# A change to a kernel

A Trainium2 kernel in Tile. Each change is traced through the code before it is run; then its result is given, and at the end why.

## The inputs

From the reference program:

~~~python
D_MODEL = 1024
BATCH = 1
SEQ = 1024
DEPTH = 1
DEC_BATCH = 8
DEC_SEQ = 8
PAST_LEN = 4096
PAGE_SIZE = 128
POOL_WINDOWS = (2, 4, 8, 16)
N_POOL_GROUPS = len(POOL_WINDOWS)
POOL_WIDTH = D_MODEL // 2
POOL_GROUP_DIM = POOL_WIDTH // N_POOL_GROUPS
POOL_STATE = max(POOL_WINDOWS) - 1
ATTN_PATTERNS = ((128, 1), (512, 4), (2048, 16))
N_ATTN_GROUPS = len(ATTN_PATTERNS)
HEAD_DIM = 64
HEADS_PER_GROUP = 4
N_HEADS = N_ATTN_GROUPS * HEADS_PER_GROUP
QKV_WIDTH = N_HEADS * HEAD_DIM
ATTN_OUT_WIDTH = HEADS_PER_GROUP * HEAD_DIM
GATE_WIDTH = D_MODEL
IN_SPLITS = (POOL_WIDTH, POOL_WIDTH + QKV_WIDTH, POOL_WIDTH + 2 * QKV_WIDTH,
             POOL_WIDTH + 3 * QKV_WIDTH, POOL_WIDTH + 3 * QKV_WIDTH + GATE_WIDTH)
IN_WIDTH = POOL_WIDTH + 3 * QKV_WIDTH + 2 * GATE_WIDTH
D_FF = 4 * D_MODEL
QBLOCK = 128
EPS = 1e-6
F32 = jnp.float32
kernel_name = 'gated_pool_dilated_attn_decoder_step'
_drawn_inputs = setup_inputs
def setup_inputs(seed: int = 0) -> dict:
    key = jax.random.key(seed)
    ks = jax.random.split(key, 20)
    nrm = lambda k, shape, sc: jax.random.normal(k, shape, F32) * sc
    return {
        'x_prompt': nrm(ks[0], (BATCH, SEQ, D_MODEL), 1.0),
        'x_sample': nrm(ks[1], (DEC_BATCH, DEC_SEQ, D_MODEL), 1.0),
        'state_pool': nrm(ks[2], (DEPTH, DEC_BATCH, POOL_STATE, POOL_WIDTH), 1.0),
        'cache_kv1': nrm(ks[3], (DEPTH, DEC_BATCH, min(ATTN_PATTERNS[0][0], PAST_LEN), 2, HEADS_PER_GROUP, HEAD_DIM), 1.0),
        'cache_kv2': nrm(ks[4], (DEPTH, DEC_BATCH, min(ATTN_PATTERNS[1][0], PAST_LEN), 2, HEADS_PER_GROUP, HEAD_DIM), 1.0),
        'cache_kv3': nrm(ks[5], (DEPTH, DEC_BATCH, min(ATTN_PATTERNS[2][0], PAST_LEN), 2, HEADS_PER_GROUP, HEAD_DIM), 1.0),
        'ln1': 1.0 + nrm(ks[6], (DEPTH, D_MODEL), 0.02),
        'w_in': nrm(ks[7], (DEPTH, D_MODEL, IN_WIDTH), D_MODEL ** -0.5),
        'q_norm': 1.0 + nrm(ks[8], (DEPTH, N_HEADS, HEAD_DIM), 0.02),
        'k_norm': 1.0 + nrm(ks[9], (DEPTH, N_HEADS, HEAD_DIM), 0.02),
        'pool_lin': nrm(ks[10], (DEPTH, N_POOL_GROUPS, POOL_GROUP_DIM, POOL_GROUP_DIM), POOL_GROUP_DIM ** -0.5),
        'pool_scale': 1.0 + nrm(ks[11], (DEPTH, POOL_WIDTH), 0.02),
        'w_pa': nrm(ks[12], (DEPTH, POOL_WIDTH, D_MODEL), POOL_WIDTH ** -0.5),
        'w_pb': nrm(ks[13], (DEPTH, ATTN_OUT_WIDTH, D_MODEL), ATTN_OUT_WIDTH ** -0.5),
        'w_o': nrm(ks[14], (DEPTH, D_MODEL, D_MODEL), D_MODEL ** -0.5),
        'ln2': 1.0 + nrm(ks[15], (DEPTH, D_MODEL), 0.02),
        'w_up': nrm(ks[16], (DEPTH, D_MODEL, D_FF), D_MODEL ** -0.5),
        'w_down': nrm(ks[17], (DEPTH, D_FF, D_MODEL), D_FF ** -0.5),
    }
def setup_inputs(seed=0):
    import zlib
    import numpy as np
    out = dict(_drawn_inputs(seed))
    spreads = {}
    factors = {'ln1': 2.726, 'q_norm': 8.0, 'k_norm': 3.852, 'pool_scale': 5.874, 'ln2': 9.881}
    for name, (base, spread) in spreads.items():
        noise = np.random.default_rng([zlib.crc32(name.encode()), seed]).standard_normal(out[name].shape)
        drawn = base * np.exp(spread * noise) if base else spread * noise
        out[name] = __import__('jax').numpy.asarray(drawn.astype(out[name].dtype))
    for name, factor in factors.items():
        out[name] = (out[name] * factor).astype(out[name].dtype)
    return out
~~~

## The kernel

This version passes the check below. Parts that the changes do not touch are left out, as marked.

~~~python
from contextlib import ExitStack
import concourse.bass as bass
import concourse.tile as tile
from concourse import mybir
from concourse._compat import with_exitstack
F32 = mybir.dt.float32
F32R = mybir.dt.float32r
AF = mybir.ActivationFunctionType
ALU = mybir.AluOpType
AX = mybir.AxisListType
PSUM = bass.MemoryType.PSUM
DRAM = bass.MemoryType.DRAM
P = 128
D = 1024
SEQ = 1024
NB, NT = 8, 8
TOK = SEQ + NB * NT
KD = D // P
CH = 384
# ... lines 20 to 23 left out
DIL = (1, 4, 16)
HD = 64
KPC = 4
LOWP = -1500
@with_exitstack
def decoder_step(ctx, tc, i, o):
    nc = tc.nc
    v_, s_, g_, t_ = nc.vector, nc.scalar, nc.gpsimd, nc.tensor
    dma = nc.sync.dma_start
# ... lines 33 to 38 stand in the diff
    off = [0]
    def take(n):
# ... lines 41 to 47 stand in the diff
    wqs = cp.tile([P, 6], F32, name="wqs")
    xms = cp.tile([P, 9], F32, name="xms")
# ... lines 50 to 55 left out
    wp = pool("w")
    throttle = []
    def split(dst_hi, dst_lo, src):
        ins = s_.activation(dst_hi, src, AF.Copy)
        v_.tensor_tensor(dst_lo, src, dst_hi.bitcast(F32), op=ALU.subtract)
# ... lines 61 to 69 stand in the diff
            ins = split(wt[:, 0, a:a + 512], wt[:, 1, a:a + 512], raw)
        throttle.append(ins)
        return wt
    def by_k(wt, kb=KD):
# ... lines 74 to 85 left out
    amix_d = [dp.tile([P, 4, 2, CH], F32, name=f"amix_d{c}") for c in range(3)]
    attn_d = [dp.tile([P, 2, 2, CH], F32, name=f"attn_d{c}") for c in range(3)]
    mix_d = [[dp.tile([P, 2, 6 - 4 * j, CH], F32, name=f"mix_d{c}_{j}") for j in range(2)] for c in range(3)]
    rb_d = dp.tile([P, TOK], F32, name="rb_d")
# ... lines 90 to 103 stand in the diff
        return rb
    dma(cols, i["cols"])
    ctx.enter_context(tc.manual_schedule(engines={mybir.EngineType.PE}))
    pb, pb2, psm, psm2 = ExitStack(), ExitStack(), ExitStack(), ExitStack()
    pa, px = ExitStack(), ExitStack()
    sp1 = psm.enter_context(tc.tile_pool(name="smp1", bufs=1, side="right", reuse_waits="tile"))
    xp = pa.enter_context(tc.tile_pool(name="pooling", bufs=1, side="right", reuse_waits="tile"))
    xq = px.enter_context(tc.tile_pool(name="xp", bufs=1, reuse_waits="tile"))
    ps = px.enter_context(tc.tile_pool(name="ps_a", bufs=1, space=PSUM))
    rb_s = xp.tile([P, TOK], F32, name="rb_s")
# ... lines 114 to 120 stand in the diff
    def split_x(c, k):
        c0, n = CHUNKS[c]
        hi, lo = (act[s][k][:, c0:c0 + n] for s in range(2))
        s_.activation(hi, xs[c, k], AF.Copy, scale=ln1[:, k:k + 1])
        v_.scalar_tensor_tensor(lo, xs[c, k], ln1[:, k:k + 1], hi.bitcast(F32), op0=ALU.mult, op1=ALU.subtract)
    def first(j):
# ... lines 127 to 129 left out
    L = 15 + SEQ
    LS = L + NB * 23
    exts = {}
    def pool_input(ja, wt, c, hooks=(None, None)):
# ... lines 134 to 140 left out
    def pool_evac(ja, c, pts):
        c0, n = CHUNKS[c]
        for m in range(2):
            ext = exts[2 * ja + m]
            npr = min(n, SEQ - c0)
            s_.copy(ext[:, 15 + c0:15 + c0 + npr], pts[m][:, :npr])
            if npr < n:
# ... lines 148 to 154 stand in the diff
    dma(cst, i["consts"])
    lin = xp.tile([P, 4, P], F32, name="lin")
    dma(lin, i["lin"])
    v_.tensor_scalar(wqs, wqc, HD ** -0.5, None, op0=ALU.mult)
    open_ext(0)
# ... lines 160 to 166 stand in the diff
                t_.matmul(rt[b][:w], xs[c, k][:, b * P:b * P + w], ones[:, :1], start=(k == 0), stop=(k == KD - 1))
# ... lines 168 to 173 left out
    def x_scale(c):
        c0, n = CHUNKS[c]
        rb = bcast(rtok[:, 3 * c:3 * c + 3], n, xq, ps, f"x{c}")
# ... lines 177 to 202 left out
    def pooling(g):
        ext = exts[g]
        smp = ext[:, L:].rearrange("p (b t) -> p b t", b=NB)
        v_.tensor_tensor(ext[:, 15:L], ext[:, 15:L], rb_s[:, :SEQ], op=ALU.mult)
        v_.tensor_tensor(smp[:, :, 15:], smp[:, :, 15:], rb_s[:, SEQ:].rearrange("p (t b) -> p b t", b=NB), op=ALU.mult)
        dma_st(o["pool_prompt"][g], ext[:, SEQ:SEQ + 15])
# ... lines 209 to 220 stand in the diff
        v_.scalar_tensor_tensor(smp[:, :, 15:], cur[:, L:].rearrange("p (b t) -> p b t", b=NB)[:, :, 15:], 1.0 / w,
                                smp[:, :, 15:], op0=ALU.mult, op1=ALU.subtract)
        return a, smp[:, :, 15:].rearrange("p b t -> p t b")
    def pool_branch():
        for g in range(4):
            dp_, ds_ = pooling(g)
# ... lines 227 to 238 stand in the diff
                dma_st(amix_d[c][:, g, :, :n], st[:, :, :n].bitcast(F32))
    ap1 = pb.enter_context(tc.tile_pool(name="att1", bufs=1, reuse_waits="tile"))
    ps = pb.enter_context(tc.tile_pool(name="ps_b", bufs=1, space=PSUM, reuse_waits="tile"))
# ... lines 242 to 248 stand in the diff
        if now:
            r = run()
# ... lines 251 to 257 stand in the diff
                active.remove(r)
        cool[0] -= 1
        if waiting and cool[0] <= 0:
            r = waiting.pop(0)
            if not next(r, True):
                active.append(r)
            cool[0] = 2
# ... lines 265 to 284 stand in the diff
                    hs = slice(h * HD, (h + 1) * HD)
                    if j == 0:
# ... lines 287 to 311 stand in the diff
                    rows = slice(e * HD, (e + 1) * HD)
# ... lines 313 to 354 stand in the diff
        v_.tensor_tensor(w, e, den, op=ALU.mult)
        v_.tensor_reduce(mm, w.rearrange("p g h -> p h g"), axis=AX.X, op=ALU.add)
        v_.reciprocal(mm, mm)
        v_.tensor_tensor(e, e, mm.unsqueeze(1).to_broadcast([P, 3, 4]), op=ALU.mult)
        return e
    def weigh(oc, e):
        for g in range(3):
            v_.tensor_tensor(oc[g], oc[g], e[:, g, :].unsqueeze(2).to_broadcast([P, 4, HD]), op=ALU.mult)
# ... lines 363 to 369 stand in the diff
    def split_ps(hi, lo, src):
# ... lines 371 to 378 stand in the diff
            dma(lv, src[:, 512:])
        else:
            for q in range(2):
                src = qkv_d[2][q].rearrange("(n r) c -> r n c", r=8)[r]
# ... lines 383 to 385 left out
    def strided_attention(g, r, h=0):
# ... lines 387 to 390 left out
        keys = []
        for j, (ld, lv) in enumerate(blocks):
            own = j == len(blocks) - 1
# ... lines 394 to 401 stand in the diff
            dst = o_d[2].rearrange("(n r) c -> r n c", r=8)[r]
        dma_st(dst, oc)
# ... lines 404 to 436 stand in the diff
                        ap=[[512, NT * NB], [DIL[2] * NB * 512, KPC], [1, 256]])
            dma(t[64 * hf:64 * hf + 64], a)
# ... lines 439 to 452 stand in the diff
        nm = osm[:, g, :, 64]
        v_.tensor_reduce(nm, sc.rearrange("p i h -> p h i"), axis=AX.X, op=ALU.max, negate=True)
        v_.tensor_tensor(sc, sc, nm.unsqueeze(1).to_broadcast([P, 65, 4]), op=ALU.add)
        s_.activation(sc, sc, AF.Exp)
        v_.tensor_reduce(osm[:, g, :, 65], sc.rearrange("p i h -> p h i"), axis=AX.X, op=ALU.add)
        acc = osm[:, g, :, :64]
# ... lines 459 to 469 left out
    def sample_shared_keys(g, qkv):
        R = DIL[g]
        U = NT // R
        mask = (ms0, ms1)[g]
# ... lines 474 to 492 stand in the diff
                    dst = qS[rows, :, h // 2, :].rearrange("p b (u r h) -> p b u r h", u=U, r=R)[:, :, :, r, h]
# ... lines 494 to 518 stand in the diff
                v_.memset(pT, 0.0)
# ... lines 520 to 552 stand in the diff
                s_.activation(e, e, AF.Exp)
                v_.tensor_tensor(w, e, den, op=ALU.mult)
                v_.tensor_reduce(mm, w.rearrange("p g h -> p h g"), axis=AX.X, op=ALU.add)
                yield
        v_.reciprocal(mm, mm)
        v_.tensor_tensor(e, e, mm.unsqueeze(1).to_broadcast([P, 3, 4]), op=ALU.mult)
        weigh([osm[:, g, :, :64] for g in range(3)], e)
# ... lines 560 to 566 stand in the diff
    for g in range(2):
# ... lines 568 to 579 left out
    for g in (2, 1, 0):
        if g == 1:
            assert "p" in done
# ... lines 583 to 592 stand in the diff
        dma_st(o[f"kv{g + 1}_sample"][W - NT:].rearrange("t b c -> (t b) c"), qkv[:64, 256:])
        dma_st(new_d[g].rearrange("t b c -> (t b) c"), qkv[:64])
        if g == 2:
# ... lines 596 to 602 stand in the diff
        if g == 1:
# ... lines 604 to 608 left out
        for b in range(8):
            t0 = b * P
            name = f"{g}_{b}"
            qkv, vt = qkv_block(g, wts, b, name, False)
            if SEQ - t0 <= WIN[g]:
# ... lines 614 to 617 left out
                else:
                    dma_st(dst[:, :256], qkv[:, 256:512])
                    dma_st(dst[:, 256:], vt)
# ... lines 621 to 627 stand in the diff
            for _ in range(3 if g == 2 else 1):
                own_step(1)
            if g == 0 and b == 4:
# ... lines 631 to 637 stand in the diff
    psm.close()
    pc = ExitStack()
    gp = pc.enter_context(tc.tile_pool(name="gates", bufs=1, side="right", reuse_waits="tile"))
    rb_g = gp.tile([P, TOK], F32, name="rb_g")
    dma(rb_g, rb_d)
    units = [(c, m) for c in range(3) for m in range(2)]
    def gate(x, d, c, m, wt, bufs):
# ... lines 645 to 651 stand in the diff
        return t
    for d in range(4):
        wga = by_k(panel(i["w_in"][11 + d], f"ga{d}"))
        sga = [gate("a", d, c, m, wga, 6) for c, m in units]
        if d == 0:
            while active or waiting:
# ... lines 658 to 660 left out
            abp = pc.enter_context(tc.tile_pool(name="ab", bufs=1, reuse_waits="tile"))
            psc = pc.enter_context(tc.tile_pool(name="ps_c", bufs=1, space=PSUM, reuse_waits="tile"))
# ... lines 663 to 668 left out
        for u, (c, m) in enumerate(units):
            n = CHUNKS[c][1]
# ... lines 671 to 684 stand in the diff
    yp = pool("y", reuse_waits="tile")
# ... lines 686 to 688 left out
    hp = pd.enter_context(tc.tile_pool(name="h", bufs=1, side="right", reuse_waits="tile"))
    ps = pd.enter_context(tc.tile_pool(name="ps_d", bufs=1, space=PSUM, reuse_waits="tile"))
# ... lines 691 to 694 left out
    sqa = [hp.tile([P, n], F32, name=f"sqa{c}") for c, (c0, n) in enumerate(CHUNKS)]
    hms = hp.tile([P, 9], F32, name="hms")
# ... lines 697 to 703 stand in the diff
        for b, w in ((slice(0, n // P), P), (slice(n // P, 3), n % P)):
# ... lines 705 to 708 left out
    def norm_scale(c):
        c0, n = CHUNKS[c]
        rb = bcast(hr[:, 3 * c:3 * c + 3], n, hp, ps, f"h{c}")
        s_.copy(rbh[:, c0:c0 + n], rb[:, :n])
    todo = []
# ... lines 714 to 720 stand in the diff
                po = acc_tile(f"ph{kk}_{c}")
                gemm(po[:, :n], KD, lambda s, k: wt[:, s, k, m * P:(m + 1) * P], lambda s, k: act[s][k][:, c0:c0 + n])
                v_.tensor_tensor(y[kk][:, c0:c0 + n], po[:, :n], xr[:, m, :n], op=ALU.add)
# ... lines 724 to 730 stand in the diff
                    todo.pop(0)()
# ... lines 732 to 739 left out
    fp = None
    for f in range(NG):
        wt = by_k(panel(i["w_up"][f], f"u{f}"))
        zz = []
        for c, (c0, n) in enumerate(CHUNKS):
# ... lines 745 to 751 left out
            if fp is None:
# ... lines 753 to 763 stand in the diff
                v_.tensor_tensor(z[:, m, 1, :n], q[:, :n], z[:, m, 0, :n].bitcast(F32), op=ALU.subtract)
# ... lines 765 to 771 stand in the diff
                if f == NG - 1:
                    dma_st(o["yT"][k * P:(k + 1) * P, c0:c0 + n], yc)
    shifts = []
    for g, rows in ((2, 60), (1, 63), (0, 60)):
        src, dst = i[f"cache_kv{g + 1}"], o[f"kv{g + 1}_sample"]
# ... lines 777 to 784 left out
def _constants(np):
    q, k = np.arange(128)[:, None], np.arange(128)[None, :]
    z = lambda ok: np.where(ok, 0.0, NEG)
    parts = [
# ... lines 789 to 795 stand in the diff
    ]
    t, h, j = (q // 4) % 8, q % 4, np.arange(136)[None, :]
    for r in (1, 4):
        new = j - 128
        ok = np.where(j < 128, j * r + t % r >= t, (new <= t) & ((t - new) % r == 0))
# ... lines 801 to 806 stand in the diff
    "yT": (1024, 1088), "pool_prompt": (4, 128, 15), "pool_sample": (4, 128, 8, 15),
# ... lines 808 to 862 left out
    for name, shape in _OUTS.items():
# ... lines 864 to 868 left out
~~~

## The check

Each version is built for the chip and then run in the instruction-level simulator with its race detector on. The run must end, and the outputs must be finite and agree with the reference within bounds. A version can fail by a data race, a semaphore race, a deadlock, NaN or inf, wrong values, a read of memory that it has not written, or a refusal by the build. The simulator fills memory that was never written with NaN and refuses most reads of bytes that still belong to an earlier tile. Tile gives a tile its slot at its first write; tiles of one tag take their slots in the order in which the code first writes them, while other ready work may be reordered; a deadlock over slots is found when the kernel is built. The race detector takes semaphore waits and drains, with what follows from them, as order. Queue order serves between TensorE's matmuls and transposes, except in the row-tile case below; on another engine it does not order a compute instruction's write after an earlier compute instruction's read, whatever the distance. It also counts as data races, when nothing orders them, two engines on one PSUM bank and 32-partition quadrant, reads included; two matmuls from different row tiles of one tiling mode into one bank and quadrant; and two Pool instructions in which different Q7 cores both read or both write the same 16 partitions, the cores being counted from each operand's start partition. A wait on an engine's compute instruction covers its earlier compute instructions. Most reads of SBUF or PSUM bytes last written under another tensor's name are refused, padding included.

## Change 1, to the kernel above

~~~diff
--- before.py
+++ after.py
@@ -33,6 +33,10 @@
     dma_st = nc.sync.dma_start
     def pool(name, bufs=1, **kw):
         return ctx.enter_context(tc.tile_pool(name=name, bufs=bufs, **kw))
+    turn = {}
+    def rr(p, shape, dt, name, tag, bufs):
+        n = turn[p, tag] = turn.get((p, tag), -1) + 1
+        return p.tile(shape, dt, name=name, tag=f"{tag}.{n % bufs}", bufs=1)
     cp = pool("const")
     cst = cp.tile([P, i["consts"].shape[1]], F32, name="cst")
     cols = cp.tile([P, i["cols"].shape[1]], F32, name="cols")
@@ -41,7 +45,7 @@
         r = cst[:, off[0]:off[0] + n]
         off[0] += n
         return r
-    ident, m1, m3, swap, halves, hmask, icnt, ms0, ms1, hsel = (take(n) for n in (128, 256, 128, 128, 64, 1, 15, 136, 136, 4))
+    ident, m1, m3, halves, hmask, icnt, ms0, ms1, hsel, bsel = (take(n) for n in (128, 256, 128, 64, 1, 15, 136, 136, 4, 4))
     ln1, ln2, pscale, wqc = cols[:, 0:8], cols[:, 8:16], cols[:, 16:20], cols[:, 20:26]
     ones = cp.tile([P, P], F32, name="ones")
     mhalf = cp.tile([P, 8], F32, name="mhalf")
@@ -61,9 +65,9 @@
         return ins
     def panel(src, name, between=None):
         n = src.shape[1]
-        wt = wp.tile([P, 2, 2048], F32R, name=f"w_{name}", tag="w", bufs=3)
+        wt = rr(wp, [P, 2, 2048], F32R, name=f"w_{name}", tag="w", bufs=3)
         for a in range(0, n, 512):
-            raw = wp.tile([P, 512], F32, name=f"raw_{name}_{a}", tag="raw", bufs=4)
+            raw = rr(wp, [P, 512], F32, name=f"raw_{name}_{a}", tag="raw", bufs=4)
             dma(raw, src[:, a:a + 512])
             if between is not None:
                 between(a // 512)
@@ -90,14 +94,17 @@
     new_d = [dp.tile([NT, NB, 768], F32, name=f"new_d{g}") for g in range(3)]
     so_d = [dp.tile([NT, NB, 4, 66], F32, name=f"so_d{g}") for g in range(2)]
     acc_p = pool("acc", space=PSUM)
-    def acc_tile(name):
-        return acc_p.tile([P, 512], F32, name=name, tag="acc", bufs=4)
+    BANK = {"q": 0, "k": 1, "v": 2, "m": 3}
+    def bank(kind, name):
+        return acc_p.tile([P, 512], F32, name=name, tag=f"acc.{BANK[kind]}", bufs=1)
+    def acc_tile(name, tag="acc", bufs=4):
+        return rr(acc_p, [P, 512], F32, name, tag, bufs)
     def bcast(r, n, pool_sb, pool_ps, tag):
-        dg = pool_sb.tile([P, 3, P], F32, name=f"dg_{tag}", tag="dg", bufs=1)
+        dg = pool_sb.tile([P, 3, P], F32, name=f"dg_{tag}", tag="dg")
         for b in range(3):
             m = min(P, n - b * P)
             v_.tensor_scalar(dg[:m, b, :m], ident[:m, :m], r[:m, b:b + 1], None, op0=ALU.mult)
-        rb = pool_ps.tile([P, CH], F32, name=f"rb_{tag}", tag="rb", bufs=1)
+        rb = pool_ps.tile([P, CH], F32, name=f"rb_{tag}", tag="rb")
         for b in range(3):
             m = min(P, n - b * P)
             t_.matmul(rb[:, b * P:b * P + m], ones[:m], dg[:m, b, :m], start=True, stop=True)
@@ -114,7 +121,7 @@
     xs = {}
     def load_x(c, j):
         c0, n = CHUNKS[c]
-        x = xq.tile([P, 2, CH], F32, name=f"xs{c}_{j}", tag="xs", bufs=8)
+        x = rr(xq, [P, 2, CH], F32, name=f"xs{c}_{j}", tag="xs", bufs=8)
         dma(x[:, :, :n], i["xT"][:, 2 * j:2 * j + 2, c0:c0 + n])
         for k in range(2):
             xs[c, 2 * j + k] = x[:, k, :n]
@@ -148,7 +155,7 @@
                 s_.copy(ext[:, L:].rearrange("p (b t) -> p b t", b=NB)[:, :, 15:],
                         pts[m][:, npr:n].rearrange("p (t b) -> p b t", b=NB))
     def open_ext(g):
-        exts[g] = xp.tile([P, LS], F32, name=f"ext{g}", tag="ext", bufs=4)
+        exts[g] = rr(xp, [P, LS], F32, name=f"ext{g}", tag="ext", bufs=4)
         v_.memset(exts[g][:, :15], 0.0)
         dma(exts[g][:, L:].rearrange("p (b t) -> p b t", b=NB)[:, :, :15], i["stateT"][g])
     wt = by_k(panel(i["w_in"][0], "a0", first))
@@ -160,7 +167,7 @@
     open_ext(1)
     def x_sums(c):
         n = CHUNKS[c][1]
-        rt = [ps.tile([P, 1], F32, name=f"rt{c}_{b}", tag="rt", bufs=3) for b in range(3)]
+        rt = [rr(ps, [P, 1], F32, name=f"rt{c}_{b}", tag="rt", bufs=3) for b in range(3)]
         for k in range(KD):
             for b in range(3):
                 w = min(P, n - b * P)
@@ -209,12 +216,12 @@
         dma_st(o["pool_sample"][g], smp[:, :, 8:])
         cur, w = ext, 1
         for st in range(g + 1):
-            nxt = xp.tile([P, LS], F32, name=f"win{g}_{st}", tag="win", bufs=2)
+            nxt = rr(xp, [P, LS], F32, name=f"win{g}_{st}", tag="win", bufs=2)
             lo = 2 * w - 1
             v_.tensor_tensor(nxt[:, lo:], cur[:, lo:], cur[:, lo - w:LS - w], op=ALU.add)
             cur, w = nxt, 2 * w
         a, ssum = ext[:, 15:L], cur[:, 15:L]
-        fx = xp.tile([P, 15], F32, name=f"fx{g}", tag="fx", bufs=1)
+        fx = xp.tile([P, 15], F32, name=f"fx{g}", tag="fx")
         v_.tensor_tensor(fx[:, :w - 1], ssum[:, :w - 1], icnt[:, :w - 1], op=ALU.mult)
         v_.tensor_tensor(a[:, :w - 1], fx[:, :w - 1], a[:, :w - 1], op=ALU.subtract)
         v_.scalar_tensor_tensor(a[:, w - 1:], ssum[:, w - 1:], 1.0 / w, a[:, w - 1:], op0=ALU.mult, op1=ALU.subtract)
@@ -227,12 +234,12 @@
             yield
             for c, (c0, n) in enumerate(CHUNKS):
                 yield
-                pl = acc_tile(f"pl{g}_{c}")
+                pl = bank("m", f"pl{g}_{c}")
                 npr = min(n, SEQ - c0)
                 t_.matmul(pl[:, :npr], lin[:, g, :], dp_[:, c0:c0 + npr], start=True, stop=True)
                 if npr < n:
                     t_.matmul(pl[:, npr:n].rearrange("p (t b) -> p t b", b=NB), lin[:, g, :], ds_, start=True, stop=True)
-                st = sp1.tile([P, 2, CH], F32R, name=f"am{g}_{c}", tag="pc", bufs=2)
+                st = rr(sp1, [P, 2, CH], F32R, name=f"am{g}_{c}", tag="pc", bufs=2)
                 s_.activation(st[:, 0, :n], pl[:, :n], AF.Copy, scale=pscale[:, g:g + 1])
                 v_.scalar_tensor_tensor(st[:, 1, :n], pl[:, :n], pscale[:, g:g + 1], st[:, 0, :n].bitcast(F32),
                                         op0=ALU.mult, op1=ALU.subtract)
@@ -242,7 +249,7 @@
     osm = sp1.tile([P, 3, 4, 66], F32, name="osm")
     active, waiting, cool = [], [], [0]
     done = set()
-    def start(gen, tag, now=False):
+    def start(gen, tag, now=False, first=False):
         def run():
             yield from gen
             done.add(tag)
@@ -251,7 +258,7 @@
             next(r)
             active.append(r)
         else:
-            waiting.append(run())
+            waiting.insert(0 if first else len(waiting), run())
     def step():
         for r in list(active):
             if next(r, True):
@@ -265,20 +272,20 @@
     def qkv_block(g, wts, blk, name, sample):
         n = NB * NT if sample else P
         cols_ = slice(blk * P, blk * P + n)
-        qkv = ap1.tile([P, 768], F32, name=f"qkv{name}", tag="qkv", bufs=2)
+        qkv = rr(ap1, [P, 768], F32, name=f"qkv{name}", tag="qkv", bufs=2)
         vt = qkv[:n, 512:]
         if g == 0 and not sample:
-            vt = ap.tile([P, 256], F32, name=f"v{name}", tag="ldv", bufs=6)
-        sq = ap1.tile([P, HD], F32, name=f"sq{name}", tag="sq", bufs=2)
+            vt = rr(ap, [P, 256], F32, name=f"v{name}", tag="v0", bufs=3)
         for j in range(3):
-            pt = acc_tile(f"p{'qkv'[j]}{name}")
+            pt = bank("qkv"[j], f"p{'qkv'[j]}{name}")
             wt = by_k(wts[j])
             gemm(pt[:n, :256], KD, lambda s, k: act[s][k][:, cols_], lambda s, k: wt[:, s, k, :])
             if j < 2:
-                ms = ap1.tile([P, 4], F32, name=f"ms{name}_{j}", tag="ms", bufs=4)
-                r = ap1.tile([P, 4], F32, name=f"mr{name}_{j}", tag="mr", bufs=4)
+                ms = rr(ap1, [P, 4], F32, name=f"ms{name}_{j}", tag="ms", bufs=4)
+                r = rr(ap1, [P, 4], F32, name=f"mr{name}_{j}", tag="mr", bufs=4)
                 for h in range(4):
-                    s_.activation(sq[:n], pt[:n, h * HD:(h + 1) * HD], AF.Square, accum_out=ms[:n, h:h + 1])
+                    s_.activation(qkv[:n, j * 256 + h * HD:j * 256 + (h + 1) * HD], pt[:n, h * HD:(h + 1) * HD], AF.Square,
+                                  accum_out=ms[:n, h:h + 1])
                 v_.tensor_scalar(ms[:n], ms[:n], 1.0 / HD, xeps[:n, blk:blk + 1], op0=ALU.mult, op1=ALU.add)
                 g_.tensor_tensor(r[:n], ms[:n], mhalf[:n, :4], op=ALU.pow)
                 for h in range(4):
@@ -287,25 +294,26 @@
                         s_.activation(qkv[:n, hs], pt[:n, hs], AF.Copy, scale=r[:n, h:h + 1])
                     else:
                         v_.scalar_tensor_tensor(qkv[:n, 256 + h * HD:256 + (h + 1) * HD], pt[:n, hs], r[:n, h:h + 1],
-                                                wrow[:n, 1, hs], op0=ALU.mult, op1=ALU.mult)
+                                                wrow[:n, hs], op0=ALU.mult, op1=ALU.mult)
             else:
                 s_.activation(vt, pt[:n, :256], AF.Copy, scale=rtok[:n, blk:blk + 1])
             step()
         return qkv, vt
-    def transposed(g, src, name, k_only=False, n=P):
-        tp = ps.tile([P, 4, P], F32, name=f"tq{name}", tag="t", bufs=2)
+    def transposed(g, src, name, k_only=False, n=P, tag="qkT"):
+        tp = rr(ps, [P, 4, P], F32, name=f"tq{name}", tag="t", bufs=2)
         for j in range(2 if k_only else 0, 4):
             t_.transpose(tp[:, j, :n], src[:n, j * P:(j + 1) * P], ident[:n, :n])
-        qkT = ap.tile([P, 4, P], F32, name=f"qkT{name}", tag="qkT", bufs=4)
+        qkT = rr(ap, [P, 4, P], F32, name=f"qkT{name}", tag=tag, bufs=2)
         for j in range(0 if k_only else 2):
             s_.activation(qkT[:, j, :n], tp[:, j, :n], AF.Copy, scale=wqs[:, 2 * g + j:2 * g + j + 1])
         v_.tensor_copy(qkT[:, 2:, :n], tp[:, 2:, :n])
         return qkT
-    def attention(g, keys, qT, out, name):
+    def attention(g, keys, qT, name, local):
+        st = rr(ap, [P, 8], F32, name=f"st{name}", tag="st", bufs=6)
         nk = len(keys)
         mask = m3 if g == 2 else (m1 if nk == 2 else m1[:, P:])
         W = nk * P
-        sc = [ps.tile([P, 2, 256], F32, name=f"s{name}_{e}", tag="s", bufs=2) for e in range(2)]
+        sc = [rr(ps, [P, 2, 256], F32, name=f"s{name}_{e}", tag="s", bufs=2) for e in range(2)]
         for hp in range(2):
             for j, (kT, _) in enumerate(keys):
                 for e in range(2):
@@ -313,42 +321,44 @@
                     t_.matmul(sc[e][:, hp, j * P:(j + 1) * P], qT[rows, hp, :], kT[rows, 2 + hp, :], start=True, stop=True)
         sms = []
         for e in range(2):
-            sm = ap.tile([P, 2, 256], F32, name=f"sm{name}_{e}", tag="sm", bufs=3)
+            sm = rr(ap, [P, 2, 256], F32, name=f"sm{name}_{e}", tag="sm", bufs=3)
             sms.append(sm)
             v_.tensor_tensor(sm[:, :, :W], sc[e][:, :, :W], mask.unsqueeze(1).to_broadcast([P, 2, W]), op=ALU.add)
-            v_.tensor_reduce(out[:, 256 + e:260:2], sm[:, :, :W], axis=AX.X, op=ALU.max, negate=True)
+            v_.tensor_reduce(st[:, e:4:2], sm[:, :, :W], axis=AX.X, op=ALU.max, negate=True)
             for hp in range(2):
                 h = 2 * hp + e
-                s_.activation(sm[:, hp, :W], sm[:, hp, :W], AF.Exp, bias=out[:, 256 + h:257 + h],
-                              accum_out=out[:, 260 + h:261 + h])
+                s_.activation(sm[:, hp, :W], sm[:, hp, :W], AF.Exp, bias=st[:, h:h + 1],
+                              accum_out=st[:, 4 + h:5 + h])
         yield
         yield
         pTs = []
         for e in range(2):
-            tp = ps.tile([P, 4, P], F32, name=f"tp{name}_{e}", tag="t", bufs=2)
+            tp = rr(ps, [P, 4, P], F32, name=f"tp{name}_{e}", tag="t", bufs=2)
             for hp in range(2):
                 for j in range(nk):
                     t_.transpose(tp[:, hp * nk + j, :], sms[e][:, hp, j * P:(j + 1) * P], ident)
-            pT = ap.tile([P, 4, P], F32, name=f"pT{name}_{e}", tag="pT", bufs=3)
+            pT = rr(ap, [P, 4, P], F32, name=f"pT{name}_{e}", tag="pT", bufs=3)
             pTs.append(pT)
             s_.copy(pT[:, :2 * nk, :], tp[:, :2 * nk, :])
-            if e == 0:
-                yield
+            yield
+        po = bank("m", f"po{name}")[:, :256]
         for e in range(2):
-            if e == 0:
-                po = acc_tile(f"po{name}")[:, :256]
             for hp in range(2):
                 h = 2 * hp + e
                 for j, (_, vr) in enumerate(keys):
                     t_.matmul(po[:, h * HD:(h + 1) * HD], pTs[e][:, hp * nk + j, :], vr[:, h * HD:(h + 1) * HD],
                               start=(j == 0), stop=(j == nk - 1))
-            if e == 0:
-                yield
+        if local:
+            out = rr(ap, [P, 264], F32, name=f"oc{name}", tag="oc0", bufs=2)
+        else:
+            out = rr(ap, [P, 264], F32, name=f"oc{name}", tag="oc", bufs=1)
         s_.copy(out[:, :256], po)
+        v_.tensor_copy(out[:, 256:], st)
+        return out
     def weights(nm, den, name):
-        mm = ap.tile([P, 4], F32, name=f"cm{name}", tag="cm", bufs=2)
-        e = ap.tile([P, 3, 4], F32, name=f"ce{name}", tag="ce", bufs=2)
-        w = ap.tile([P, 3, 4], F32, name=f"cw{name}", tag="cw", bufs=2)
+        mm = rr(ap, [P, 4], F32, name=f"cm{name}", tag="cm", bufs=2)
+        e = rr(ap, [P, 3, 4], F32, name=f"ce{name}", tag="ce", bufs=2)
+        w = rr(ap, [P, 3, 4], F32, name=f"cw{name}", tag="cw", bufs=2)
         v_.tensor_reduce(mm, nm.rearrange("p g h -> p h g"), axis=AX.X, op=ALU.min)
         v_.tensor_tensor(e, mm.unsqueeze(1).to_broadcast([P, 3, 4]), nm, op=ALU.subtract)
         s_.activation(e, e, AF.Exp)
@@ -363,7 +373,7 @@
         v_.tensor_tensor(oc[0], oc[0], oc[1], op=ALU.add)
         v_.tensor_tensor(oc[0], oc[0], oc[2], op=ALU.add)
     def store_attn(tp, n, t0, name):
-        st = ap.tile([P, 2, 2, P], F32R, name=f"at{name}", tag="at", bufs=1)
+        st = ap.tile([P, 2, 2, P], F32R, name=f"at{name}", tag="at")
         split_ps(st[:, :, 0, :n], st[:, :, 1, :n], tp)
         c = t0 // CH
         dma_st(attn_d[c][:, :, :, t0 - c * CH:t0 - c * CH + n], st[:, :, :, :n].bitcast(F32))
@@ -371,8 +381,8 @@
         s_.activation(hi, src, AF.Copy)
         v_.tensor_tensor(lo, src, hi.bitcast(F32), op=ALU.subtract)
     def load_block(g, r, h, name):
-        ld = ap.tile([P, 512], F32, name=f"ld{name}", tag="ld", bufs=2)
-        lv = ap.tile([P, 256], F32, name=f"lv{name}", tag="ldv", bufs=6)
+        ld = rr(ap, [P, 512], F32, name=f"ld{name}", tag="ld", bufs=2)
+        lv = rr(ap, [P, 256], F32, name=f"lv{name}", tag="ldv", bufs=4)
         if g == 1:
             src = qkv_d[1][h].rearrange("(l r) c -> r l c", r=4)[r]
             dma(ld, src[:, :512])
@@ -394,8 +404,7 @@
             qkT = transposed(g, ld, name if own else name + "p", not own)
             keys.append((qkT, lv))
         yield
-        oc = ap.tile([P, 264], F32, name=f"oc{name}", tag="oc", bufs=3)
-        yield from attention(g, keys, qkT, oc, name)
+        oc = yield from attention(g, keys, qkT, name, False)
         if g == 1:
             dst = o_d[1][h].rearrange("(l r) c -> r l c", r=4)[r]
         else:
@@ -404,33 +413,35 @@
     prev0 = {}
     def local_attention(b, qkv, vt):
         name = f"g0b{b}"
+        yield
+        yield
+        qkT = transposed(0, qkv, name, tag="qkT0")
+        prev0[b] = (qkT, vt)
+        start(local_rest(b), (0, b), first=True)
+    def local_rest(b):
+        name = f"g0b{b}"
         t0 = b * P
-        yield
-        yield
-        qkT = transposed(0, qkv, name)
-        prev0[b] = (qkT, vt)
-        yield
-        oc = [ap.tile([P, 264], F32, name=f"oc{name}", tag="oc", bufs=3)]
-        yield from attention(0, ([prev0[b - 1]] if b else []) + [prev0[b]], qkT, oc[0], name)
+        qkT = prev0[b][0]
+        oc = yield from attention(0, ([prev0[b - 1]] if b else []) + [prev0[b]], qkT, name, True)
         while not {(2, r, 0) for r in range(8)} | {(1, r, b // 4) for r in range(4)} <= done:
             yield
-        ol = ap.tile([P, 2, 264], F32, name=f"ol{name}", tag="ol", bufs=1)
+        ol = ap.tile([P, 2, 264], F32, name=f"ol{name}", tag="ol")
         dma(ol[:, 0, :], o_d[1][b // 4][t0 % 512:t0 % 512 + P])
         dma(ol[:, 1, :], o_d[2][t0:t0 + P])
-        md = ap.tile([P, 3, 8], F32, name=f"md{name}", tag="md", bufs=2)
-        v_.tensor_copy(md[:, 0, :], oc[0][:, 256:])
+        md = rr(ap, [P, 3, 8], F32, name=f"md{name}", tag="md", bufs=2)
+        v_.tensor_copy(md[:, 0, :], oc[:, 256:])
         v_.tensor_copy(md[:, 1:, :], ol[:, :, 256:])
         e = weights(md[:, :, :4], md[:, :, 4:], name)
-        o3 = [x[:, :256].rearrange("p (h d) -> p h d", h=4) for x in (oc[0], ol[:, 0, :], ol[:, 1, :])]
+        o3 = [x[:, :256].rearrange("p (h d) -> p h d", h=4) for x in (oc, ol[:, 0, :], ol[:, 1, :])]
         weigh(o3, e)
         yield
         yield
-        tp = ps.tile([P, 4, P], F32, name=f"tc{name}", tag="t", bufs=2)
+        tp = rr(ps, [P, 4, P], F32, name=f"tc{name}", tag="t", bufs=2)
         for j in range(2):
-            t_.transpose(tp[:, j, :], oc[0][:, j * P:(j + 1) * P], ident)
+            t_.transpose(tp[:, j, :], oc[:, j * P:(j + 1) * P], ident)
         store_attn(tp[:, :2, :], P, t0, name)
     def piece(kv, j, name):
-        t = sp1.tile([P, KPC, 256], F32, name=f"pc{name}", tag="pc", bufs=2)
+        t = rr(sp1, [P, KPC, 256], F32, name=f"pc{name}", tag="pc", bufs=2)
         src = i["cache_kv3"]
         for hf in range(2):
             a = bass.AP(tensor=src.tensor, offset=src.offset + (64 * hf + j) * DIL[2] * NB * 512 + kv * 256,
@@ -439,14 +450,14 @@
         return t
     def sample_own_keys(qs):
         g = 2
-        sc = sp1.tile([P, 65, 4], F32, name="sc", tag="sc", bufs=1)
+        sc = sp1.tile([P, 65, 4], F32, name="sc", tag="sc")
         for j in range(0, 64, KPC):
             t = piece(0, j, f"k{j}")
             v_.tensor_tensor(t, t, qs[:, :256].unsqueeze(1).to_broadcast([P, KPC, 256]), op=ALU.mult)
             v_.tensor_reduce(sc[:, j:j + KPC, :].rearrange("p i h -> p (i h)"),
                              t.rearrange("p i (h d) -> p (i h) d", h=4), axis=AX.X, op=ALU.add)
             yield
-        st = sp1.tile([P, 256], F32, name="ss", tag="ss", bufs=1)
+        st = sp1.tile([P, 256], F32, name="ss", tag="ss")
         v_.tensor_tensor(st, qs[:, :256], qs[:, 256:512], op=ALU.mult)
         v_.tensor_reduce(sc[:, 64, :], st.rearrange("p (h d) -> p h d", h=4), axis=AX.X, op=ALU.add)
         v_.tensor_scalar(sc[:, 64, :], sc[:, 64, :], hmask, None, op0=ALU.add)
@@ -474,19 +485,22 @@
         yield
         yield
         qkT = transposed(g, qkv, f"s{g}", n=64)
-        qkn = sp.tile([P, 4, 64], F32, name=f"qkn{g}", tag="qkn", bufs=1)
+        qkn = sp.tile([P, 4, 64], F32, name=f"qkn{g}", tag=f"qkn{g}")
         v_.tensor_copy(qkn, qkT[:, :, :64])
+        while g == 0 and (1, "s") not in done:
+            yield
         for bg in range(2):
             name = f"s{g}{bg}"
             bs = slice(4 * bg, 4 * bg + 4)
-            s = acc_tile(f"ps{name}")
+            p = sp.tile([P, 136], F32, name=f"p{name}", tag="sp")
+            ob = rr(sp, [P, 66], F32, name=f"ob{name}", tag="ob", bufs=2)
             for r in range(R):
-                kt = sp.tile([P, 2, 4, 136], F32, name=f"kt{name}_{r}", tag="kt", bufs=2)
+                kt = rr(sp, [P, 2, 4, 136], F32, name=f"kt{name}_{r}", tag="kt", bufs=2)
                 for pr in range(2):
                     dma(kt[:, pr, :, :128], i[f"kT{g + 1}"][r, :, pr, bs, :])
                 v_.tensor_copy(kt[:, :, :, 128:],
                                qkn[:, 2:, :].rearrange("p j (t b) -> p j b t", b=NB)[:, :, bs, :])
-                qS = sp.tile([P, 4, 2, 32], F32, name=f"qS{name}_{r}", tag="qS", bufs=2)
+                qS = sp.tile([P, 4, 2, 32], F32, name=f"qS{name}_{r}", tag="qS")
                 v_.memset(qS, 0.0)
                 for h in range(4):
                     rows = slice((h % 2) * HD, (h % 2 + 1) * HD)
@@ -494,25 +508,29 @@
                     src = qkn[rows, h // 2, :].rearrange("p (u r b) -> p b u r", u=U, r=R)[:, bs, :, r]
                     v_.tensor_copy(dst, src)
                 yield
+                yield
+                s = bank("m", f"ps{name}_{r}")
                 for pr in range(2):
                     for b in range(4):
                         t_.matmul(s[32 * b:32 * b + 32, :136], qS[:, b, pr, :], kt[:, pr, b, :],
-                                  start=(r == 0 and pr == 0), stop=(r == R - 1 and pr == 1))
-            p = sp.tile([P, 136], F32, name=f"p{name}", tag="sp", bufs=1)
-            ob = sp.tile([P, 66], F32, name=f"ob{name}", tag="ob", bufs=2)
-            v_.tensor_tensor(p, s[:, :136], mask, op=ALU.add)
+                                  start=(pr == 0), stop=(pr == 1))
+                v_.tensor_tensor(p, s[:, :136], p if r else mask, op=ALU.add)
             v_.tensor_reduce(ob[:, 64:65], p, axis=AX.X, op=ALU.max, negate=True)
             s_.activation(p, p, AF.Exp, bias=ob[:, 64:65], accum_out=ob[:, 65:66])
-            vn = sp.tile([NT, 4, 256], F32, name=f"vn{name}", tag="kt", bufs=2)
-            dma(vn, new_d[g][:, bs, 512:])
-            yield
-            yield
-            tp = ps.tile([P, 4, P], F32, name=f"tp{name}", tag="t", bufs=2)
+            vn = sp.tile([32, 256], F32, name=f"vn{name}", tag="vn")
+            for t in range(NT):
+                dma(vn[4 * t:4 * t + 4], new_d[g][t, bs, 512:])
+            px = sp.tile([P, NT, 4], F32, name=f"px{name}", tag="px")
+            v_.tensor_tensor(px, p[:, 128:].unsqueeze(2).to_broadcast([P, NT, 4]),
+                             bsel.unsqueeze(1).to_broadcast([P, NT, 4]), op=ALU.mult)
+            yield
+            yield
+            tp = rr(ps, [P, 4, P], F32, name=f"tp{name}", tag="t", bufs=2)
             t_.transpose(tp[:, 0, :], p[:, :128], ident)
-            t_.transpose(tp[:NT, 1, :], p[:, 128:], ident)
-            pn = sp.tile([NT, P], F32, name=f"pn{name}", tag="pn", bufs=1)
-            v_.tensor_copy(pn, tp[:NT, 1, :])
-            pT = sp.tile([P, 4, R, 32], F32, name=f"pT{name}", tag="spT", bufs=1)
+            t_.transpose(tp[:32, 1, :], px.rearrange("p t b -> p (t b)"), ident)
+            pn = sp.tile([32, P], F32, name=f"pn{name}", tag="pn")
+            v_.tensor_copy(pn, tp[:32, 1, :])
+            pT = sp.tile([P, 4, R, 32], F32, name=f"pT{name}", tag="spT")
             if R == 1:
                 v_.tensor_copy(pT.rearrange("p b r c -> p (b r c)"), tp[:, 0, :])
             else:
@@ -520,33 +538,40 @@
                 for r in range(R):
                     view = lambda a: a.rearrange("p b (u r h) -> p b u r h", u=U, r=R)[:, :, :, r, :]
                     v_.tensor_copy(view(pT[:, :, r, :]), view(tp[:, 0, :].rearrange("p (b c) -> p b c", b=4)))
-            yield
-            po = acc_tile(f"po{name}")[:, :256]
-            for b in range(4):
-                t_.matmul(po[32 * b:32 * b + 32, :], pn[:, 32 * b:32 * b + 32], vn[:, b, :], start=True, stop=False)
+            od = sp.tile([P, 4, HD], F32, name=f"od{name}", tag="od")
+            of = od.rearrange("p h d -> p (h d)")
             for r in range(R):
-                vt = sp.tile([P, 4, 256], F32, name=f"vt{name}_{r}", tag="kt", bufs=2)
+                vt = rr(sp, [P, 4, 256], F32, name=f"vt{name}_{r}", tag="kt", bufs=2)
                 dma(vt, i[f"cache_kv{g + 1}"].rearrange("(m r) b c -> r m b c", r=R)[r][:, bs, 256:])
                 yield
+                po = bank("m", f"po{name}_{r}")[:, :256]
+                if r == 0:
+                    t_.matmul(po, pn, vn, start=True, stop=False)
                 for b in range(4):
-                    t_.matmul(po[32 * b:32 * b + 32, :], pT[:, b, r, :], vt[:, b, :], start=False, stop=(r == R - 1))
-            od = sp.tile([P, 4, HD], F32, name=f"od{name}", tag="od", bufs=1)
-            v_.tensor_tensor(od, po.rearrange("p (h d) -> p h d", h=4), hsel.unsqueeze(2).to_broadcast([P, 4, HD]), op=ALU.mult)
+                    t_.matmul(po[32 * b:32 * b + 32, :], pT[:, b, r, :], vt[:, b, :], start=(r > 0), stop=True)
+                if r == 0:
+                    s_.copy(of, po)
+                else:
+                    v_.tensor_tensor(of, of, po, op=ALU.add)
+            v_.tensor_tensor(od, od, hsel.unsqueeze(2).to_broadcast([P, 4, HD]), op=ALU.mult)
             v_.tensor_reduce(ob[:, :64], od.rearrange("p h d -> p d h"), axis=AX.X, op=ALU.add)
             for b in range(4):
                 dma_st(so_d[g][:, 4 * bg + b], ob[32 * b:32 * b + 32])
         dma(osm[:64, g], so_d[g].rearrange("t b h c -> (t b) h c"))
     def sample_finish():
+        while not {(0, "s"), (1, "s")} <= done:
+            yield
         nm, den = osm[:, :, :, 64], osm[:, :, :, 65]
-        mm = ap.tile([P, 4], F32, name="sfm", tag="cm", bufs=2)
-        e = ap.tile([P, 3, 4], F32, name="sfe", tag="ce", bufs=2)
-        w = ap.tile([P, 3, 4], F32, name="sfw", tag="cw", bufs=2)
-        res = sp.tile([P, 256], F32, name="sres", tag="od", bufs=1)
+        mm = rr(ap, [P, 4], F32, name="sfm", tag="cm", bufs=2)
+        e = rr(ap, [P, 3, 4], F32, name="sfe", tag="ce", bufs=2)
+        w = rr(ap, [P, 3, 4], F32, name="sfw", tag="cw", bufs=2)
+        res = sp.tile([P, 256], F32, name="sres", tag="od")
         v_.tensor_reduce(mm, nm.rearrange("p g h -> p h g"), axis=AX.X, op=ALU.min)
         for op in (ALU.min, ALU.add):
             yield
-            pw = ps.tile([P, 4, P], F32, name=f"sfp{int(op == ALU.add)}", tag="t", bufs=2)
-            t_.matmul(pw[:, 0, :4], swap, mm, start=True, stop=True)
+            pw = rr(ps, [P, 4, P], F32, name=f"sfp{int(op == ALU.add)}", tag="t", bufs=2)
+            for a in (0, 64):
+                t_.matmul(pw[a:a + 64, 0, :4], ident[:, 64 - a:128 - a], mm, start=True, stop=True)
             v_.tensor_tensor(mm, mm, pw[:, 0, :4], op=op)
             if op == ALU.min:
                 v_.tensor_tensor(e, mm.unsqueeze(1).to_broadcast([P, 3, 4]), nm, op=ALU.subtract)
@@ -560,7 +585,7 @@
         v_.tensor_copy(res.rearrange("p (h d) -> p h d", h=4), osm[:, 0, :, :64])
         yield
         yield
-        pt = ps.tile([P, 4, P], F32, name="sft", tag="t", bufs=2)
+        pt = rr(ps, [P, 4, P], F32, name="sft", tag="t", bufs=2)
         for j in range(2):
             t_.matmul(pt[:, j, :64], res[:, j * P:(j + 1) * P], halves, start=True, stop=True)
         store_attn(pt[:, :2, :64], 64, SEQ, "s")
@@ -583,10 +608,9 @@
             pa.close()
             ap = pb2.enter_context(tc.tile_pool(name="att2", bufs=1, reuse_waits="tile"))
             sp = psm2.enter_context(tc.tile_pool(name="smp2", bufs=1, side="right", reuse_waits="tile"))
-        wrow = ap1.tile([P, 2, 256], F32, name=f"wrow{g}", tag="wrow", bufs=1)
+        wrow = ap1.tile([P, 256], F32, name=f"wrow{g}", tag="wrow")
         nq = i["qk_norm"]
-        dma(wrow, bass.AP(tensor=nq.tensor, offset=nq.offset + g * 512, ap=[[0, P], [256, 2], [1, 256]]))
-        v_.tensor_scalar(wrow[:, 0, :], wrow[:, 0, :], HD ** -0.5, None, op0=ALU.mult)
+        dma(wrow, bass.AP(tensor=nq.tensor, offset=nq.offset + g * 512 + 256, ap=[[0, P], [1, 256]]))
         wts = [panel(i["w_in"][2 + 3 * j + g], f"qkv{g}_{j}") for j in range(3)]
         qkv, _ = qkv_block(g, wts, 8, f"s{g}", True)
         W = WIN[g]
@@ -596,7 +620,9 @@
             qs = sp1.tile([P, 768], F32, name="qs")
             for hf in range(2):
                 dma(qs[64 * hf:64 * hf + 64], new_d[g].rearrange("t b c -> (t b) c"))
-            v_.tensor_tensor(qs[:, :256], qs[:, :256], wrow[:, 0, :], op=ALU.mult)
+            wq = sp1.tile([P, 256], F32, name="wq", tag="ss")
+            dma(wq, bass.AP(tensor=nq.tensor, offset=nq.offset + g * 512, ap=[[0, P], [1, 256]]))
+            v_.scalar_tensor_tensor(qs[:, :256], wq, HD ** -0.5, qs[:, :256], op0=ALU.mult, op1=ALU.mult)
             own_keys = sample_own_keys(qs)
         else:
             start(sample_shared_keys(g, qkv), (g, "s"), now=True)
@@ -621,7 +647,7 @@
             if g > 0:
                 dma_st(qkv_d[g][b // 4][t0 % 512:t0 % 512 + P], qkv)
             else:
-                start(local_attention(b, qkv, vt), (0, b), now=True)
+                start(local_attention(b, qkv, vt), (0, "in", b), now=True)
             if g == 1 and b == 3:
                 for r in range(4):
                     start(strided_attention(1, r, 0), (1, r, 0))
@@ -631,7 +657,6 @@
                 while (2, "own") not in done:
                     own_step(1)
                 start(sample_finish(), "s", now=True)
-                assert {(0, "s"), (1, "s")} <= done
     while "s" not in done:
         step()
     psm2.close()
@@ -645,7 +670,7 @@
         c0, n = CHUNKS[c]
         pg = acc_tile(f"pg{x}{d}_{c}_{m}")
         gemm(pg[:, :n], KD, lambda s, k: wt[:, s, k, m * P:(m + 1) * P], lambda s, k: act[s][k][:, c0:c0 + n], step)
-        t = gp.tile([P, CH], F32, name=f"sg{x}{d}_{c}_{m}", tag=f"sg{x}", bufs=bufs)
+        t = rr(gp, [P, CH], F32, name=f"sg{x}{d}_{c}_{m}", tag=f"sg{x}", bufs=bufs)
         v_.tensor_tensor(t[:, :n], pg[:, :n], rb_g[:, c0:c0 + n], op=ALU.mult)
         s_.activation(t[:, :n], t[:, :n], AF.Sigmoid)
         step()
@@ -671,14 +696,14 @@
             ms = slice(m * P, (m + 1) * P)
             name = f"{d}_{c}_{m}"
             ga, gb = sga[u], gate("b", d, c, m, wgb, 2)
-            pa_ = psc.tile([P, CH], F32, name=f"pa{name}", tag="pa", bufs=2)
+            pa_ = rr(psc, [P, CH], F32, name=f"pa{name}", tag="pa", bufs=2)
             gemm(pa_[:, :n], 4, lambda s, k: wab[:, s, k, ms], lambda s, k: ab[c][:, k, s, :n])
-            pb_ = psc.tile([P, CH], F32, name=f"pb{name}", tag="pb", bufs=2)
+            pb_ = rr(psc, [P, CH], F32, name=f"pb{name}", tag="pb", bufs=2)
             gemm(pb_[:, :n], 2, lambda s, k: wab[:, s, 4 + k, ms], lambda s, k: ab[c][:, 4 + k, s, :n])
             v_.tensor_tensor(ga[:, :n], pa_[:, :n], ga[:, :n], op=ALU.mult)
             v_.tensor_tensor(gb[:, :n], pb_[:, :n], gb[:, :n], op=ALU.mult)
             v_.tensor_tensor(ga[:, :n], ga[:, :n], gb[:, :n], op=ALU.add)
-            st = gp.tile([P, 2, CH], F32R, name=f"mx{name}", tag="mx", bufs=2)
+            st = rr(gp, [P, 2, CH], F32R, name=f"mx{name}", tag="mx", bufs=2)
             split(st[:, 0, :n], st[:, 1, :n], ga[:, :n])
             dma_st(mix_d[c][d // 3][:, :, 2 * (d % 3) + m, :n], st[:, :, :n].bitcast(F32))
     pc.close()
@@ -697,7 +722,7 @@
     hr = hp.tile([P, 9], F32, name="hr")
     def norm_sums(c):
         n = CHUNKS[c][1]
-        rt = ps.tile([P, 3], F32, name=f"rth{c}", tag="rt", bufs=1)
+        rt = ps.tile([P, 3], F32, name=f"rth{c}", tag="rt")
         for b in range(3):
             w = min(P, n - b * P)
             t_.matmul(rt[:w, b:b + 1], sqa[c][:, b * P:b * P + w], ones[:, :1], start=True, stop=True)
@@ -714,7 +739,7 @@
     for d in range(4):
         wt = by_k(panel(i["w_o"][d], f"o{d}"))
         for c, (c0, n) in enumerate(CHUNKS):
-            xr = hp.tile([P, 2, CH], F32, name=f"xr{d}_{c}", tag="xr", bufs=2)
+            xr = rr(hp, [P, 2, CH], F32, name=f"xr{d}_{c}", tag="xr", bufs=2)
             dma(xr[:, :, :n], i["xT"][:, 2 * d:2 * d + 2, c0:c0 + n])
             for m in range(2):
                 kk = 2 * d + m
@@ -724,7 +749,7 @@
                 if kk == 0:
                     s_.activation(sqa[c], y[kk][:, c0:c0 + n], AF.Square)
                 else:
-                    sq = hp.tile([P, CH], F32, name=f"hq{kk}_{c}", tag="hq", bufs=2)
+                    sq = rr(hp, [P, CH], F32, name=f"hq{kk}_{c}", tag="hq", bufs=2)
                     s_.activation(sq[:, :n], y[kk][:, c0:c0 + n], AF.Square)
                     v_.tensor_tensor(sqa[c], sqa[c], sq[:, :n], op=ALU.add)
                 if todo:
@@ -753,11 +778,11 @@
                 pd.close()
                 fp = ctx.enter_context(tc.tile_pool(name="ffn", bufs=1, side="right", reuse_waits="tile"))
                 ps = ctx.enter_context(tc.tile_pool(name="ps_e", bufs=1, space=PSUM, reuse_waits="tile"))
-            z = fp.tile([P, 2, 2, CH], F32R, name=f"z{f}_{c}", tag="z", bufs=4)
+            z = rr(fp, [P, 2, 2, CH], F32R, name=f"z{f}_{c}", tag="z", bufs=4)
             zz.append(z)
             for m in range(2):
-                r = fp.tile([P, CH], F32, name=f"r{f}_{c}_{m}", tag="r", bufs=2)
-                q = fp.tile([P, CH], F32, name=f"q{f}_{c}_{m}", tag="q", bufs=2)
+                r = rr(fp, [P, CH], F32, name=f"r{f}_{c}_{m}", tag="r", bufs=2)
+                q = rr(fp, [P, CH], F32, name=f"q{f}_{c}_{m}", tag="q", bufs=2)
                 v_.scalar_tensor_tensor(r[:, :n], pzs[m][:, :n], 0.0, rbh[:, c0:c0 + n], op0=ALU.max, op1=ALU.mult)
                 s_.activation(z[:, m, 0, :n], r[:, :n], AF.Square)
                 v_.tensor_tensor(q[:, :n], r[:, :n], r[:, :n], op=ALU.mult)
@@ -765,7 +790,7 @@
         wt = by_k(panel(i["w_down"][f], f"d{f}"), 2)
         for c, (c0, n) in enumerate(CHUNKS):
             for k in range(KD):
-                py = ps.tile([P, CH], F32, name=f"py{f}_{c}_{k}", tag="py", bufs=4)
+                py = rr(ps, [P, CH], F32, name=f"py{f}_{c}_{k}", tag="py", bufs=4)
                 gemm(py[:, :n], 2, lambda s, m: wt[:, s, m, k * P:(k + 1) * P], lambda s, m: zz[c][:, m, s, :n])
                 yc = y[k][:, c0:c0 + n]
                 v_.tensor_tensor(yc, yc, py[:, :n], op=ALU.add)
@@ -789,7 +814,6 @@
         np.eye(128),
         z(k >= q), z(k <= q),
         z((k <= q) & ((q - k) % 2 == 0)),
-        (q == (k + 64) % 128) * 1.0,
         (q % 64 == k[:, :64]) * 1.0,
         z(q < 64),
         np.broadcast_to(1.0 / np.arange(1, 16), (128, 15)),
@@ -801,6 +825,7 @@
         parts.append(z(ok))
     parts += [
         (np.arange(4)[None, :] == h) * 1.0,
+        (np.arange(4)[None, :] == q // 32) * 1.0,
     ]
     return np.ascontiguousarray(np.concatenate(parts, axis=1).astype(np.float32))
 _OUTS = {
~~~

### Trace

1. Hunks in order.
- `rr` replaces `tag=..., bufs=n` by n tags of one buffer each, used round robin (SBUF and PSUM).
- Constants: `swap` (128 columns) goes; `bsel` (4) is appended.
- `panel`, `load_x`, `open_ext`, `x_sums`, `win`, `pc`, `sg`, `pa`, `pb`, `mx`, `xr`, `hq`, `z`, `r`, `q`, `py`: moved to `rr`.
- `bank(kind)` fixes q, k, v, m on `acc.0` to `acc.3`; `acc_tile` rotates over the same four tags.
- `start` gains `first`.
- `qkv_block`: the Square scratch moves from `sq` into `qkv`; g0 values get tag `v0` (3); `wrow` holds only k.
- `transposed`: tag `qkT` (2) or `qkT0` (2). `attention`: statistics in `st`, one yield per pT, out allocated late (`oc0` 2, `oc` 1).
- `local_attention` is split, `local_rest` queued in front.
- `sample_shared_keys`: one PSUM group per r, new `vn` [32,256], `px`, `pn` [32,128], per-r output sum in `od`.
- `sample_finish`: waits for both samples; two `ident` matmuls replace `swap`.
- `wq` under tag `ss`; the assertion at b == 4 goes.

2. Constants. The takes run 128, 256, 128, 64, 1, 15, 136, 136, 4, 4. The parts are eye, m1 (two), m3, halves, hmask, icnt, ms0, ms1, hsel, bsel. The order agrees, and `q // 32` gives a (128,4) block. The host-side shape of `consts` is in left-out lines; the tile takes it from the input.

3. Swap. For a = 0, `ident[:, 64:128]` gives out[j] = mm[64+j]; for a = 64, `ident[:, 0:64]` gives out[64+j] = mm[j]. Output partitions 0-63 and 64-127 are different quadrants, so `start=True` of the second clears nothing of the first. Same result as `swap`.

4. q scaling. `wq` reads offset g*512, `wrow` reads g*512+256. For samples, qs·wq·HD^-0.5 equals the old product. `wrow[:n, hs]` is k's row. `wq` and `st` "ss" share one slot; `wq` is last read before `sample_own_keys` starts. Every byte read is DMA-written first.

5. Square scratch. ACT writes `qkv[:n, j*256+...]`, then ACT (j = 0) or DVE (j = 1) overwrites it. Nothing reads the squares; only `ms` is read. Tile tracks the write-after-write.

6. New keys. Partition q = 32b + 4t + h. `px[q, t, b'] = p[q,128+t]·(b' == q//32)`, flattened to row 4t+b'. `vn[4t:4t+4] = new_d[g][t, bs, 512:]` has rows 4t+b. So pn.T @ vn selects the own batch. `tp[:32, 1, :]` is written by a [128,32] transpose, and `pn` copies exactly those 32 rows.

7. Accumulation flags. The Trainium skill's PSUM page says the start flag clears written bits over the bank and the quadrants written. r = 0: `t_.matmul(po, pn, vn, start=True)` covers all four quadrants × 256 columns; then four matmuls with start False add, one per quadrant. r = 1..3: start True per quadrant, then `of += po`, with r = 0 copied first. Scores: pr = 0 starts each quadrant, pr = 1 adds; `p` begins from mask at r = 0. Is pn (K = 32, M = 128) against pT (K = 128, M = 32) a row-tile conflict? They are different tiling modes, and the detector counts row tiles of one mode; queue order covers the rest.

8. Bank m held over a yield? `pl`: matmul, two readers, no yield. `po` in `attention`: allocated after the last yield, read by `s_.copy` before any. `s` and the sample `po`: allocated after the yield, evacuated in the same step. q, k, v: evacuated before `step()`. So no bank is left open for another generator here.

9. Gates. `pg = acc_tile(...)` rotates through `acc.3` while `gemm(..., step)` may run a generator that takes `bank("m")` = `acc.3`. PE order is manual, so a `po` issued inside a pg group on `acc.3` would wait for an evacuation behind it: deadlock. Can they meet? If pool_input took 12 acc tiles (lines left out), the d = 0 "a" units take acc.0, 1, 2, 3, 0, 1, so unit 3 is the dangerous one.
Number g0's prompt steps 1-24, three per block. Block 7's `local_attention` starts after step 24: step 25 second yield, 26 transposes and queues `local_rest`. With an empty queue that step also pops it: scores at 26, yield 27, pT at 28 and 29, po at 30. With one hook and one trailing step per gate, units 0-2 take steps 25-30, and unit 3's hook is 31. The po at 30 comes in unit 2's trailing step, with pg (acc.2) finished. With more hooks per gemm, po falls still earlier. Block 6's po is at 27.

10. Does the queue stay non-empty and shift that by one? By the printed pop rule (one per two steps, locals in front), the remaining strided generators should have drained before block 7, since g0 has about 13 pops for 4 strided and 8 locals, with locals inserted singly. That is near, not generous; the exact starts and gemm's hook are in left-out lines. No meeting is shown.

11. Locals' slots. `vt` of b+3 is written in block b+3, slot of b, released by po of `local_rest(b+1)`, which falls at step 3 of block b+3 or one step later. PE reaches it without needing that evacuation first; the next v gemm comes in block b+4. `qkT0(b+2)` is written at block b+3 step 2; scores of b+1, its slot's last reader, are at block b+2 step 2 or 3. `oc0(b+2)` at block b+4 step 3, or one step later, needs `oc0(b)` released; local b transposes about two steps after its po, provided the strided tags in `done` are complete. (1,r,0) and (2,r,0) are popped during g1; (1,r,1) start early in g0, before b = 4 needs them at about block 6.

12. `sm` (3) and `pT` (3), where attentions come at spacing two: A uses 0,1, B uses 2,0, C uses 1,2; each reuse then comes after the earlier reader in the active list's order. In g0 a local's scores can come one step from a strided one's, and that order is not kept there. `ldv` (4) may delay a later load, but its slot is freed by an earlier po.

13. Samples. g0 waits `while g == 0 and (1, "s") not in done`; qkn has one tag per g. `sample_finish` now waits, and `while "s" not in done` runs before `psm2.close()`. The removed assertion is replaced by that wait. (0,"s") finishes near block 4, `"s"` near block 6 or 7.

14. Space. sq and half of wrow leave; v0 and vn add about 1 KiB each, qkn 1 KiB, qS returns 1 KiB. Growth is small; the total cannot be formed. PSUM: acc 4 + t 2 + s 2 = 8 banks.

15. Weighing: no certain fault follows. The riskiest access is bank m beside the rotating gate tile on `acc.3`; the count in step 9, po at step 30 before unit 3's hook, closes it. A deadlock there is the main residual. The forecast is that the version passes.

Verdict before the run: it passes the check (chance of passing: 66 in 100).

### Result

The version passed the check.

## Why change 1 passed

A near version deadlocked:

~~~text
DeadlockException: Deadlock detected!
Tile lvg1r2h1p_4330 (needed by I-4332, InstDMACopy from kernel.py::389) is waiting for a slot of tag 'ldv.0' of pool 'att2' (bufs=1); all of that tag's slots are held by lvg1r0h1p_4034.
Tile vts11_0_4144 (needed by I-4145, InstDMACopy from kernel.py::536) is waiting for a slot of tag 'kt.1' of pool 'smp2' (bufs=1); all of that tag's slots are held by vns11_4017.
Tile lvg1r2h1_4334 (needed by I-4336, InstDMACopy from kernel.py::389) is waiting for a slot of tag 'ldv.1' of pool 'att2' (bufs=1); all of that tag's slots are held by lvg1r0h1_4038.
[cut]
~~~

From that version to this one (the hunks that bear on the fault; 10 others are left out):

~~~diff
--- before.py
+++ after.py
@@ -483,6 +486,8 @@
         yield
         qkT = transposed(g, qkv, f"s{g}", n=64)
-        qkn = sp.tile([P, 4, 64], F32, name=f"qkn{g}", tag="qkn")
+        qkn = sp.tile([P, 4, 64], F32, name=f"qkn{g}", tag=f"qkn{g}")
         v_.tensor_copy(qkn, qkT[:, :, :64])
+        while g == 0 and (1, "s") not in done:
+            yield
         for bg in range(2):
             name = f"s{g}{bg}"
@@ -513,13 +518,17 @@
             v_.tensor_reduce(ob[:, 64:65], p, axis=AX.X, op=ALU.max, negate=True)
             s_.activation(p, p, AF.Exp, bias=ob[:, 64:65], accum_out=ob[:, 65:66])
-            vn = rr(sp, [NT, 4, 256], F32, name=f"vn{name}", tag="kt", bufs=2)
-            dma(vn, new_d[g][:, bs, 512:])
+            vn = sp.tile([32, 256], F32, name=f"vn{name}", tag="vn")
+            for t in range(NT):
+                dma(vn[4 * t:4 * t + 4], new_d[g][t, bs, 512:])
+            px = sp.tile([P, NT, 4], F32, name=f"px{name}", tag="px")
+            v_.tensor_tensor(px, p[:, 128:].unsqueeze(2).to_broadcast([P, NT, 4]),
+                             bsel.unsqueeze(1).to_broadcast([P, NT, 4]), op=ALU.mult)
             yield
             yield
             tp = rr(ps, [P, 4, P], F32, name=f"tp{name}", tag="t", bufs=2)
             t_.transpose(tp[:, 0, :], p[:, :128], ident)
-            t_.transpose(tp[:NT, 1, :], p[:, 128:], ident)
-            pn = sp.tile([NT, P], F32, name=f"pn{name}", tag="pn")
-            v_.tensor_copy(pn, tp[:NT, 1, :])
+            t_.transpose(tp[:32, 1, :], px.rearrange("p t b -> p (t b)"), ident)
+            pn = sp.tile([32, P], F32, name=f"pn{name}", tag="pn")
+            v_.tensor_copy(pn, tp[:32, 1, :])
             pT = sp.tile([P, 4, R, 32], F32, name=f"pT{name}", tag="spT")
             if R == 1:
@@ -536,11 +545,10 @@
                 dma(vt, i[f"cache_kv{g + 1}"].rearrange("(m r) b c -> r m b c", r=R)[r][:, bs, 256:])
                 yield
-                yield
                 po = bank("m", f"po{name}_{r}")[:, :256]
+                if r == 0:
+                    t_.matmul(po, pn, vn, start=True, stop=False)
                 for b in range(4):
-                    t_.matmul(po[32 * b:32 * b + 32, :], pT[:, b, r, :], vt[:, b, :], start=True, stop=(r > 0))
+                    t_.matmul(po[32 * b:32 * b + 32, :], pT[:, b, r, :], vt[:, b, :], start=(r > 0), stop=True)
                 if r == 0:
-                    for b in range(4):
-                        t_.matmul(po[32 * b:32 * b + 32, :], pn[:, 32 * b:32 * b + 32], vn[:, b, :], start=False, stop=True)
                     s_.copy(of, po)
                 else:
~~~

The place most likely to break was the `kt` slots in `sample_shared_keys`. In the near version `vn` also drew from the two-slot `kt` round robin, and the r == 0 group multiplied with `vt` before `vn`. Its message has `vts11_0` waiting for `kt.1`, held by `vns11`.

The code gives the rule: PE order is manual, so `vn` is freed only after the `vt` matmuls, which need the slot that `vn` holds. In g1's own stream the two draws are consecutive and would alternate slots. Sharing `kt.1` takes an odd number of draws between them, and in the printed code only g0's sample generator can make them. The two `ldv` waits are likely stalls behind the blocked PE.

This version breaks the cycle three times:
- `vn` has its own tag: `vn = sp.tile([32, 256], F32, name=f"vn{name}", tag="vn")`.
- `t_.matmul(po, pn, vn, start=True, stop=False)` precedes the `vt` matmuls.
- `while g == 0 and (1, "s") not in done` keeps g0 out of the round robin until g1 has finished.

No run shows which of these would suffice alone. The kernel before change 1 also kept `vn` on `kt`; its `vn` matmuls came first, so `vn` did not wait for `vt`. The near deadlock was found at build, so nothing reached a chip.

The trace in hindsight. The forecast was right, but the risk it ranked first, bank m beside the gate tile on `acc.3`, is not the one that broke the near version. Steps 7 and 13 quote the saving lines, `t_.matmul(po, pn, vn, start=True)` and g0's wait, only for flags and ordering; the `kt` draws of `vn` and `vt` were never counted. Steps 9 and 10 rest on left-out lines (`pool_input`, the hook in `gemm`, the strided starts), and step 13 gives no count for "near block 4". The result settles those doubts for the build and the simulator only: no deadlock at `acc.3`, and the slots of step 11 suffice.

To carry over. When tiles move to round-robin single-slot tags under a manual PE order, list every generator that draws from the tag, and check that each holder's last PE reader is issued before the matmul that needs the next tile in that slot.
